# A change to a kernel

A Trainium2 kernel in raw Bass. Each change is traced through the code before it is run; then its result is given, and at the end why.

## The inputs

From the reference program:

~~~python
D_MODEL = 1024
BATCH = 1
SEQ = 256
DEPTH = 2
HEAD_DIM = 64
ROPE_THETA = 10000.0
Q_BLOCK = 128
LN_EPS = 1e-5
A_HEADS = 4
A_KV_RANK = 128
A_IDX_HEADS = 4
A_IDX_DIM = 64
A_TOPK_MAX = 256
B_HEADS = 4
B_BLOCK = 256
B_TOPK_BLOCKS = 3
C_HEADS = 8
C_KV_HEADS = 2
C_WINDOW = 128
N_BRANCH = 3
A_W = A_HEADS * HEAD_DIM
B_W = B_HEADS * HEAD_DIM
C_W = C_HEADS * HEAD_DIM
MIX_W = A_W + B_W + C_W
IN_SIZES = (A_W, A_KV_RANK, A_IDX_HEADS * A_IDX_DIM, A_IDX_DIM, A_IDX_HEADS,
            B_W, B_W, B_W,
            C_W, C_KV_HEADS * HEAD_DIM, C_KV_HEADS * HEAD_DIM,
            N_BRANCH * D_MODEL)
N_IN = sum(IN_SIZES)
N_EXPERTS = 16
N_GROUPS = 4
EXPERTS_PER_GROUP = N_EXPERTS // N_GROUPS
TOP_K = 2
D_EXPERT = 512
DN_ALPHA = (2 * DEPTH) ** 0.25
DN_BETA = (8 * DEPTH) ** -0.25
CHUNK = 64
N_BRANCHES = 3
BRANCH_WIDTH = 512
SB_HEADS = 8
SB_HEAD_DIM = BRANCH_WIDTH // SB_HEADS
CONV_CHANNELS = BRANCH_WIDTH
CONV_WIDTH = 31
GLA_HEADS = 4
GLA_GATE_RANK = 16
def setup_inputs(seed=0):
    out = dict(first_inputs(seed))
    for name, value in second_inputs(seed + 1).items():
        if name != "x":
            out[name + "_2"] = value
    return out
def setup_inputs(seed=0):
    import zlib
    import numpy as np
    out = dict(_drawn_inputs(seed))
    spreads = {}
    factors = {'c_sinks': 4.986, 'conv_ln_b_2': 4.765, 'gla_b_alpha_2': 8.0}
    for name, (base, spread) in spreads.items():
        noise = np.random.default_rng([zlib.crc32(name.encode()), seed]).standard_normal(out[name].shape)
        drawn = base * np.exp(spread * noise) if base else spread * noise
        out[name] = __import__('jax').numpy.asarray(drawn.astype(out[name].dtype))
    for name, factor in factors.items():
        out[name] = (out[name] * factor).astype(out[name].dtype)
    return out
~~~

## The kernel

This version passes the check below. Parts that the changes do not touch are left out, as marked.

~~~python
from contextlib import ExitStack
import concourse.bass as bass
from concourse import mybir
F32 = mybir.dt.float32
F32R = mybir.dt.float32r
I32 = mybir.dt.int32
ALU = mybir.AluOpType
ACT = mybir.ActivationFunctionType
AX = mybir.AxisListType
P = 128
DM = 1024
TT = 2
DEPTH = 2
DH = 64
# ... lines 15 to 27 left out
N_GATE = 3 * DM
# ... lines 29 to 35 left out
S_Q, S_K, S_V, CONV, L_Q, L_K, L_V, L_R, L_LR, GATE2 = 0, 512, 1024, 1536, 2560, 2816, 3072, 3584, 4096, 4112
# ... lines 37 to 56 left out
    def value(self, scale=1, more=0):
        v = self.const * scale + more
        for reg, step in self.terms:
            v = reg * (step * scale) + v
        return v
# ... lines 62 to 64 left out
    def slot(self, n):
        return self.const % n
def plan_mixer1():
    t, s, steps = 4 + 2, 0, []
    def step(kind, n_t=0, n_s=0, **more):
        nonlocal t, s
        steps.append(dict(kind=kind, t=t, s=s, **more))
        t, s = t + n_t, s + n_s
    def gate(n, half):
        step("gate", n=n, half=half)
    groups = [(1, 0), (1, 1), (2, 0), (2, 1), (3, 0), (3, 1), (0, 0), (0, 1)]
    def scores(i):
# ... lines 77 to 90 left out
    for i, (grp, tt) in enumerate(groups):
        here = dict(grp=grp, tt=tt, n=i)
        last = i == len(groups) - 1
# ... lines 94 to 109 left out
    for i, st in enumerate(steps):
# ... lines 111 to 121 left out
def plan_mixer2():
# ... lines 123 to 126 left out
    def step(kind, n_t=0, n_g=0, n_s=0, **more):
        nonlocal t, g, s
        steps.append(dict(kind=kind, t=t, g=g, s=s, **more))
        t, g, s = t + n_t, g + n_g, s + n_s
    def unit():
        k, (what, i, half) = next(units)
        if half == 0:
            fills[what, i] = g
        step("unit", n_g=2 * (half == 0), k=k, what=what, i=i, half=half, fill=fills[what, i])
    def hi():
        nonlocal n_hi
        step("hi", k=n_hi)
        n_hi += 1
    def lo():
        nonlocal n_lo
        step("lo", k=n_lo)
        n_lo += 1
    def take(n):
        nonlocal done
        step("taps", taps=(done, done + n))
        done += n
    def out(what, i):
        step(what + "_out", i=i, fill=fills[what, i])
    def group(kind, i):
        step(kind, n_t={"probs_t": 1 + groups[i][1], "values": 1}.get(kind, 0), n_s=(kind == "scores"),
             grp=groups[i][0], tt=groups[i][1], n=i)
    def plain(taps=0):
        unit()
        hi()
        lo()
        if taps:
            take(taps)
    plain()
    plain()
    out("proj", 1)
    step("conv_u")
    plain()
    step("taps_t", n_t=1)
    plain()
    step("conv_t", n_t=2)
    out("proj", 2)
    plain(3)
    plain(3)
    out("proj", 3)
    plain(3)
# ... lines 172 to 214 stand in the diff
    hi()
# ... lines 216 to 228 stand in the diff
    hi()
    step("gla_out", n_t=2)
    unit()
# ... lines 232 to 243 stand in the diff
    assert next(units, None) is None and done == TAPS and t == 36 and g == 30 and s == S_MIX2
    return steps, t
PLAN2, T_AFTER_MIX2 = plan_mixer2()
def shape_constants():
    import numpy as np
    i = np.arange(P)
# ... lines 250 to 252 left out
    earlier = np.where(k < q, 0.0, NEG)
    zero = np.zeros((P, P))
    inv = (np.float32(1.0) / (np.float32(10000.0) ** (np.arange(0, DH, 2, dtype=np.float32) / np.float32(DH)))).astype(np.float32)
    ang = np.arange(TT * P, dtype=np.float32)[:, None] * inv[None, :]
    cos, sin = np.cos(ang).astype(np.float32), np.sin(ang).astype(np.float32)
    rope = np.concatenate([cos, cos, -sin, sin], axis=1).reshape(TT, P, 4 * DH // 2)
    parts = {
# ... lines 260 to 270 left out
        "chunk_of": (q // 64 == np.arange(2)[None, :]) * 1.0,
    }
    at, n = {}, 0
    for name, a in parts.items():
        at[name] = (n, n + a.shape[1])
        n += a.shape[1]
    return np.concatenate([np.asarray(a, np.float32) for a in parts.values()], axis=1), at
def build(nc, d, const_at, stacks=2):
    d_const, out = d["shape_constants"], d["out_0_dram"]
    n_const = d_const.shape[1]
    with ExitStack() as ctx:
        def sb(name, shape, dt=F32, scope=ctx):
            return scope.enter_context(nc.sbuf_tensor(name, shape, dt))
        def sem(name):
            return ctx.enter_context(nc.semaphore(name))
        g_bank = [ctx.enter_context(nc.psum_tensor(f"g_bank{i}", [P, 512], F32)) for i in range(4)]
        t_bank = [ctx.enter_context(nc.psum_tensor(f"t_bank{i}", [P, 512], F32)) for i in range(2)]
# ... lines 288 to 295 left out
        gains = sb("gains", [P, 2, DM])
# ... lines 297 to 309 left out
        def c(name, a=0, b=None):
            lo, hi = const_at[name]
            return const[:, lo + a:(hi if b is None else lo + b)]
# ... lines 313 to 315 left out
        gate = sb("gate", [P, TT, N_GATE], scope=mix1)
# ... lines 317 to 326 left out
        probs_t = rot[:, :, DM:DM + 512].rearrange("p k (h q) -> p k h q", h=4)
# ... lines 328 to 374 left out
        proj = sb("proj", [P, TT, N_PROJ2], scope=mix2)
        gate2 = sb("gate2", [P, TT, N_GATE], scope=mix2)
        qk_t = sb("qk_t", [P, 8, TT * P], scope=mix2)
        logit = sb("logit", [P, 4, 256], scope=mix2)
        soft = sb("soft", [P, 4, 256], scope=mix2)
        probs_t2 = sb("probs_t2", [P, 2, 4, P], scope=mix2)
        conv_in = sb("conv_in", [P, 4, TAPS - 1 + TT * P], scope=mix2)
        conv_y = sb("conv_y", [P, 4, TT * P], scope=mix2)
        taps = sb("taps", [P, 4, 32], scope=mix2)
        lam = sb("lam", [P, 8], scope=mix2)
        mean_sq8 = sb("mean_sq8", [P, TT, 4], scope=mix2)
        mix_y = gate2[:, :, 0:DM]
        mix_junk = proj[:, 1, 3 * DM:4 * DM]
        gla_gain = proj[:, 0, CONV + 512:CONV + 1024]
        b_alpha = proj[:, 1, CONV + 512:CONV + 768]
        w_alpha = proj[0:16, 1, CONV + 768:CONV + 1024]
# ... lines 391 to 397 stand in the diff
        soft_heads = soft[:, :, :].rearrange("p (t a) n -> p t a n", t=2)
# ... lines 399 to 405 stand in the diff
        merged2 = proj[:, :, 512:512 + DM]
        conv_tmp = gate2[:, 0, N_GATE - 2 * TT * P:N_GATE].rearrange("p (a n) -> p a n", a=2)
        ATTN2 = (0, 1536, 2048)
        mix2.close()
        const_in, x_in, small_in, gains_in, router_in, x_out = (
            sem(n) for n in ("const_in", "x_in", "small_in", "gains_in", "router_in", "x_out"))
        landed = [sem(f"landed{i}") for i in range(2 * RING)]
        fences = {e: sem(f"fence_{i}") for i, e in enumerate(
            (nc.sync.engine, nc.scalar.engine, nc.vector.engine, nc.tensor.engine, nc.gpsimd.engine))}
        credits = sem("credits")
        hi_ready, lo_ready, w_used = sem("hi_ready"), sem("lo_ready"), sem("w_used")
        g_free = [sem(f"g_free{i}") for i in range(4)]
        t_ready, s_ready, s_free = sem("t_ready"), sem("s_ready"), sem("s_free")
        t_free = [sem(f"t_free{i}") for i in range(2)]
        xt_hi_ready, xt_ready, x_ready = sem("xt_hi_ready"), sem("xt_ready"), sem("x_ready")
        qkv_ready, lat_t_ready, kv_lat_ready, rot_ready, rot_t_ready = (
            sem(n) for n in ("qkv_ready", "lat_t_ready", "kv_lat_ready", "rot_ready", "rot_t_ready"))
        kv_lat_done, returned = sem("kv_lat_done"), sem("returned")
        relu_ready, chosen_ready, max_ready, probs_ready, probs_t_ready, attn_ready = (
            sem(n) for n in ("relu_ready", "chosen_ready", "max_ready", "probs_ready", "probs_t_ready", "attn_ready"))
        gate_ready, merged_ready, var_ready, rstd_ready, out_ready, row_out = (
            sem(n) for n in ("gate_ready", "merged_ready", "var_ready", "rstd_ready", "out_ready", "row_out"))
        router_split, aff_ready, in_grp_ready, rounds_ready, onehot_ready, onehot_t_ready, comb_slot_ready = (
            sem(n) for n in ("router_split", "aff_ready", "in_grp_ready", "rounds_ready", "onehot_ready",
                             "onehot_t_ready", "comb_slot_ready"))
        xg_hi_ready, xg_ready, silu_ready, hid_ready, hid_hi_ready, hid_t_ready, y_hi_ready, y_ready = (
            sem(n) for n in ("xg_hi_ready", "xg_ready", "silu_ready", "hid_ready", "hid_hi_ready", "hid_t_ready",
                             "y_hi_ready", "y_ready"))
        (square_ready, normed_ready, up_silu_ready, ffn_hid_ready, ffn_hi_ready, ffn_t_ready, proj_ready, conv_u_ready,
         conv_in_ready, taps_ready, qk_t_ready, logit_ready, soft_ready, log_w_ready, stick_ready, probs_t2_ready,
         branch_ready, conv_y_ready, conv_mid_ready, lr_t_ready, alpha_in_ready, alpha_soft_ready, log_alpha_ready,
         gla_q_ready, decay_ready, k_dec_ready, state_ready, merged2_ready, gate2_ready, pad_ready, mixer_in, alpha_in) = (
            sem(n) for n in (
                "square_ready", "normed_ready", "up_silu_ready", "ffn_hid_ready", "ffn_hi_ready", "ffn_t_ready",
                "proj_ready", "conv_u_ready", "conv_in_ready", "taps_ready", "qk_t_ready", "logit_ready", "soft_ready",
# ... lines 441 to 447 stand in the diff
            return (2 * u.const + h) % (2 * RING)
        def half_of(ring, u, h):
            hs = half_slot(u, h)
            return ring[:, hs // 2, (hs % 2) * HALF:(hs % 2 + 1) * HALF]
        def unit_is_used(eng, u):
            eng.wait_ge(w_used, u.value(2, 2 * RING + 2))
        def half_is_split(u, h):
            nc.tensor.wait_ge(lo_ready, u.value(2, 2 * RING + 1 + h))
        def split_hi(u, h):
# ... lines 457 to 459 left out
            nc.scalar.activation(half_of(w_hi, u, h), half_of(w_raw, u, h), ACT.Copy).then_inc(hi_ready, 1)
# ... lines 461 to 469 left out
        def mm3(dst, a_hi, a_lo, b_hi, b_lo, first, last):
            nc.tensor.matmul(dst, a_hi, b_hi, start=first, stop=False)
            nc.tensor.matmul(dst, a_hi, b_lo, start=False, stop=False)
            return nc.tensor.matmul(dst, a_lo, b_hi, start=False, stop=last)
# ... lines 474 to 476 left out
        def t_wait(t):
            nc.tensor.wait_ge(t_free[t.slot(2)], t.turn(2).value(1, 1))
            return t_bank[t.slot(2)]
# ... lines 480 to 504 left out
        def act_xt(t, quads, batches=None):
            for i, (tt, kq) in enumerate(batches or xt_batches(range(TT), range(quads))):
                nc.scalar.wait_ge(t_ready, (t + i).value(1, 1))
                nc.scalar.activation(xt_hi[:, 4 * kq:4 * kq + 4, tt * P:(tt + 1) * P],
                                     t_bank[(t + i).slot(2)][:, :].rearrange("p (a b) -> p a b", a=4),
                                     ACT.Copy).then_inc(xt_hi_ready, 1)
        def dve_xt(t, n, quads, batches=None, each=False):
            for i, (tt, kq) in enumerate(batches or xt_batches(range(TT), range(quads))):
                nc.vector.wait_ge(xt_hi_ready, (n + i).value(1, 1))
                nc.vector.tensor_tensor(xt_lo[:, 4 * kq:4 * kq + 4, tt * P:(tt + 1) * P],
                                        t_bank[(t + i).slot(2)][:, :].rearrange("p (a b) -> p a b", a=4),
                                        xt_hi[:, 4 * kq:4 * kq + 4, tt * P:(tt + 1) * P].bitcast(F32),
                                        ALU.subtract).then_inc(t_free[(t + i).slot(2)], 1)
# ... lines 518 to 527 left out
        def layer_norm(src, dst, norm, gain, bias, gains_at, times=1):
# ... lines 529 to 538 left out
            for tt in range(TT):
# ... lines 540 to 544 left out
                dve.tensor_tensor(dst[:, tt, :], dst[:, tt, :], bias, ALU.add).then_inc(row_ready, 1)
# ... lines 546 to 570 left out
        def fence(eng):
            eng.sem_inc(fences[eng.engine], 1)
# ... lines 573 to 613 left out
        def _(sp):
            sp.dma_start(const[:, :], d_const).then_inc(const_in, 16)
            sp.dma_start(x[:, :, :], d["x"].rearrange("a (t p) n -> p (a t) n", p=P)).then_inc(x_in, 16)
            def load(u, src, n=512, k=4):
                s = u.slot(RING)
                dst = w_raw[:, s, :].rearrange("p (k n) -> p k n", k=k)[:, :, 0:n]
                for h in range(2):
# ... lines 621 to 624 left out
                    sp.dma_start(dst[:, a:a + k // 2, :], src[:, a:a + k // 2, :]).then_inc(landed[hs], 16)
                    sp.sem_inc(landed[hs], 16)
# ... lines 627 to 667 left out
            if stacks == 2:
# ... lines 669 to 707 left out
                for h in range(AHEAD):
                    sp.wait_ge(lo_ready, end.value(2, 1 + h))
                    sp.sem_inc(landed[half_slot(end, h)], 32)
# ... lines 711 to 718 left out
        def _(pool):
            pool.dma_start(w_router[:, :, :], d["router_w"].rearrange("(k p) n -> p k n", p=P)).then_inc(router_in, 16)
            pool.dma_start(b_router[:, :], d["router_b"].rearrange("(a n) -> a n", a=1).to_broadcast([P, NE])).then_inc(router_in, 16)
# ... lines 722 to 777 left out
        def _(act):
# ... lines 779 to 785 left out
            def experts(at_r, rnd):
                def run(part, g):
                    count = plus(At(0, (rnd, 16)), 0, g, 4)
                    for what, e, half, place in walk(part, at_r, g):
# ... lines 790 to 817 left out
                        else:
                            act.wait_ge(s_ready, plus(at_r["s"], 0, g, 1).value(1, 1))
                            act.activation(y_hi[:, bass.ds(g, 1), :], s_bank[:, :].unsqueeze(1), ACT.Copy).then_inc(y_hi_ready, 1)
# ... lines 821 to 823 left out
            with act.Fori(0, DEPTH) as l:
# ... lines 825 to 828 left out
                for blk in range(5):
# ... lines 830 to 833 left out
                    for tt in range(TT):
                        b = (f + (2 * blk + tt)).slot(4)
                        act.activation(qkv[:, tt, blk * 512:blk * 512 + n], g_bank[b][:, 0:n], ACT.Copy).then_inc(g_free[b], 1)
                    act.drain().then_inc(qkv_ready, 1)
                    if blk == 0:
                        for tt in range(TT):
                            act.wait_ge(t_ready, (t + (4 + tt)).value(1, 1))
                            act.activation(lat_t[:, tt, :], t_bank[tt][:, 0:P], ACT.Copy).then_inc(t_free[tt], 1)
# ... lines 842 to 845 left out
                    if blk == 4:
                        act.wait_ge(kv_lat_done, l + 1)
                        for tt in range(TT):
                            b = (f + (10 + tt)).slot(4)
                            act.activation(kv_lat[:, tt, :], g_bank[b][:, 0:P], ACT.Copy).then_inc(g_free[b], 1)
                        act.drain().then_inc(kv_lat_ready, 1)
                for st in PLAN1:
                    kind = st["kind"]
                    if kind == "rt":
                        tf = t + st["t"]
                        act.wait_ge(t_ready, tf.value(1, 1))
                        act.activation(rot_t[:, 2 * st["j"]:2 * st["j"] + 2, :],
                                       t_bank[tf.slot(2)][:, :].rearrange("p (a b) -> p a b", a=2), ACT.Copy).then_inc(t_free[tf.slot(2)], 1)
                        if st["j"] == 7:
                            act.drain().then_inc(rot_t_ready, 1)
                    elif kind == "gate":
# ... lines 862 to 864 left out
                        if half:
                            unit_is_used(act, u + k)
                            for tt in range(TT):
                                b = (f + (12 + 2 * n + tt)).slot(4)
                                act.activation(gate[:, tt, n * 512:(n + 1) * 512], g_bank[b][:, :], ACT.Tanh, scale=0.5).then_inc(g_free[b], 1)
# ... lines 870 to 889 left out
                    elif kind == "probs_t":
                        for kt in range(1 + st["tt"]):
                            tf = t + (st["t"] + kt)
                            act.wait_ge(t_ready, tf.value(1, 1))
                            act.activation(probs_t[:, kt, :, :], t_bank[tf.slot(2)][:, :].rearrange("p (h q) -> p h q", h=4),
                                           ACT.Copy).then_inc(t_free[tf.slot(2)], 1)
# ... lines 896 to 905 left out
                act.activation(router_t[:, :], s_bank[0:NE, 0:TT * P], ACT.Copy).then_inc(s_free, 1)
# ... lines 907 to 909 left out
                act.activation(aff[:, :, :], t_bank[tf.slot(2)][:, 0:TT * NE].rearrange("p (a b) -> p a b", a=TT),
                               ACT.Sigmoid).then_inc(t_free[tf.slot(2)], 1)
# ... lines 912 to 922 left out
            for l in range(DEPTH):
                first, mixer, second = layer2(l, done)
                def in_root(i, n, junk):
# ... lines 926 to 929 left out
                    act.sem_inc(square_ready, 1)
# ... lines 931 to 935 left out
                def hand_over(i, n, u_last, fills, junk, factor, t_next, split):
                    act.activation(root_of[:, :], c("ones", 0, 1), ACT.Sqrt)
                    for tt in range(TT):
# ... lines 939 to 944 left out
                        for nb in range(2):
                            act.activation(junk[:, nb * 512:(nb + 1) * 512], g_bank[fills[tt][nb].slot(4)][:, :], ACT.Square,
                                           scale=DM ** -0.5 / factor, accum_out=mean_sq[:, tt, nb:nb + 1])
# ... lines 948 to 955 left out
                def feed_forward(at, i, n, w, t_next):
# ... lines 957 to 966 left out
                    def hid_t(tj, b=0):
                        for tt in range(TT):
                            tf = tj + tt
                            act.wait_ge(t_ready, tf.value(1, 1))
                            act.activation(ffn_t_hi[:, b, :, tt * P:(tt + 1) * P], t_bank[tf.slot(2)][:, 0:256].rearrange("p (a b) -> p a b", a=2),
                                           ACT.Copy).then_inc(ffn_hi_ready, 1)
# ... lines 973 to 999 left out
                def proj_out(i, fill):
                    blk = PROJ2_ORDER[i]
                    unit_is_used(act, u + UNITS2.index(("proj", i, 1)))
                    for tt in range(TT):
                        b = (f + (fill + tt)).slot(4)
                        act.activation(proj[:, tt, blk * 512:(blk + 1) * 512], g_bank[b][:, :],
                                       {4: ACT.Sigmoid, 7: ACT.Silu}.get(blk, ACT.Copy),
                                       scale=rstd_in[:, tt:tt + 1]).then_inc(g_free[b], 1)
# ... lines 1008 to 1017 left out
                for st in PLAN2:
# ... lines 1019 to 1023 left out
                    elif kind == "lr_out":
                        unit_is_used(act, u + UNITS2.index(("lr", 0, 0)))
                        b = (f + st["fill"]).slot(4)
                        act.activation(lr_t[:, :], g_bank[b][0:16, 0:TT * P], ACT.Copy).then_inc(g_free[b], 1)
                        act.drain().then_inc(lr_t_ready, 1)
                        act.sem_inc(g_free[(f + (st["fill"] + 1)).slot(4)], 1)
                    elif kind == "taps_t":
                        tf = t + st["t"]
                        act.wait_ge(t_ready, tf.value(1, 1))
                        act.activation(taps[:, :, :], t_bank[tf.slot(2)][:, 0:P].rearrange("p (c t) -> p c t", c=4),
                                       ACT.Copy).then_inc(t_free[tf.slot(2)], 1)
                        act.drain().then_inc(taps_ready, 1)
                    elif kind == "conv_t":
                        act.wait_ge(pad_ready, l + 1)
                        for tt in range(TT):
                            tf = t + (st["t"] + tt)
                            act.wait_ge(t_ready, tf.value(1, 1))
                            act.activation(conv_in[:, :, TAPS - 1 + tt * P:TAPS - 1 + (tt + 1) * P],
                                           t_bank[tf.slot(2)][:, :].rearrange("p (c n) -> p c n", c=4), ACT.Copy).then_inc(t_free[tf.slot(2)], 1)
                        act.drain().then_inc(conv_in_ready, 1)
                    elif kind == "qk":
                        for j in range(4):
                            tf = t + (st["t"] + j)
                            act.wait_ge(t_ready, tf.value(1, 1))
                            act.activation(qk_t[:, 2 * j:2 * j + 2, :], t_bank[tf.slot(2)][:, :].rearrange("p (a b) -> p a b", a=2),
                                           ACT.Copy).then_inc(t_free[tf.slot(2)], 1)
                        act.drain().then_inc(qk_t_ready, 1)
                        act.preload_act_table_set("natural_log_exp_and_others")
                    elif kind == "gate_out":
# ... lines 1053 to 1055 left out
                        unit_is_used(act, u + UNITS2.index(("gate", n, 1)))
                        for tt in range(TT):
                            b = (f + (st["fill"] + tt)).slot(4)
                            act.activation(gate2[:, tt, n * 512:(n + 1) * 512], g_bank[b][:, :], ACT.Tanh,
                                           scale=rstd_half[:, tt:tt + 1]).then_inc(g_free[b], 1)
                        act.drain().then_inc(gate2_ready, 1)
                    elif kind == "soft":
# ... lines 1063 to 1066 left out
                    elif kind == "stick":
# ... lines 1068 to 1071 left out
                    elif kind == "probs_t":
                        for kt in range(1 + st["tt"]):
                            tf = t + (st["t"] + kt)
                            act.wait_ge(t_ready, tf.value(1, 1))
                            act.activation(probs_t2[:, kt, :, :], t_bank[tf.slot(2)][:, :].rearrange("p (h q) -> p h q", h=4),
                                           ACT.Copy).then_inc(t_free[tf.slot(2)], 1)
# ... lines 1078 to 1080 left out
                    elif kind == "conv_norm":
                        act_root(At(4 + 5, (l, 11)))
                        act.wait_ge(conv_mid_ready, l + 1)
                        act.activation(proj[:, :, ATTN2[1]:ATTN2[1] + 512], proj[:, :, ATTN2[1]:ATTN2[1] + 512], ACT.Silu)
                        act.drain().then_inc(conv_ready, 1)
                    elif kind == "alpha":
                        act.preload_act_table_set("natural_log_exp_and_others")
                        act.wait_ge(alpha_in_ready, l + 1)
                        soft_tail(log_alpha.rearrange(flat), log_tmp)
                        act.drain().then_inc(alpha_soft_ready, 1)
                    elif kind == "gla_q":
                        tf = t + st["t"]
                        act.wait_ge(t_ready, tf.value(1, 1))
                        act.activation(lin_qt[:, :, :], t_bank[tf.slot(2)][:, :].rearrange("p (h n) -> p h n", h=2), ACT.Copy,
                                       scale=DH ** -0.5).then_inc(t_free[tf.slot(2)], 1)
                        act.drain().then_inc(gla_q_ready, 1)
                    elif kind == "decay":
                        tf = t + st["t"]
                        act.wait_ge(t_ready, tf.value(1, 1))
                        act.activation(decay.rearrange(flat), t_bank[tf.slot(2)][:, :], ACT.Exp).then_inc(t_free[tf.slot(2)], 1)
                        tf = t + (st["t"] + 1)
# ... lines 1102 to 1108 stand in the diff
                act_xt(t + T_AFTER_MIX2, 2, LATE_BRANCHES)
                for k in range(6):
                    ahead(u + 29, k)
                    if k == 4:
                        act_xt(t + (T_AFTER_MIX2 + 4), 2, MERGED[0])
                ahead(u + 35)
# ... lines 1115 to 1120 left out
        def _(pe):
            pe.sem_inc(w_used, 2 * RING)
            pe.sem_inc(credits, 1)
# ... lines 1124 to 1334 left out
            for l in range(DEPTH):
# ... lines 1336 to 1359 left out
                def feed_forward(at, i, w, n_xt):
                    u, f, t, s0 = at["u"], at["g"], at["t"], at["s"]
                    q0 = At(w * FB, (l, 2 * FB))
                    def gate_up(uj, sj, halves=(0, 1)):
# ... lines 1364 to 1377 left out
                        if halves[-1] == 1:
                            pe.sem_inc(s_ready, 1)
# ... lines 1380 to 1424 left out
                for st in PLAN2:
# ... lines 1426 to 1508 left out
                    elif kind == "gla_q":
                        pe.wait_ge(proj_ready, 8 * l + 6)
                        bank = t_wait(t + st["t"])
                        for a in range(4):
                            h2, tt = a // 2, a % 2
                            last = pe.transpose(bank[:, a * P:(a + 1) * P], proj[:, tt, L_Q + h2 * P:L_Q + (h2 + 1) * P], ident)
                        last.then_inc(t_ready, 1)
                    elif kind == "decay":
# ... lines 1517 to 1522 left out
                        for h2 in range(2):
                            for tt in range(TT):
                                a = h2 * 4 + tt * 2
                                last = pe.matmul(bank[:, a:a + 2], log_alpha[:, tt, h2 * P:(h2 + 1) * P], c("chunk_of"), start=True, stop=True)
                        last.then_inc(t_ready, 1)
                    elif kind == "states":
                        pe.wait_ge(k_dec_ready, l + 1)
                        pe.wait_ge(proj_ready, 8 * l + 7)
                        tt = st["half"]
# ... lines 1532 to 1539 stand in the diff
                        for tt in range(TT):
                            bank = t_wait(t + (st["t"] + tt))
                            pe.wait_ge(state_ready, 4 * l + (2 * tt + 2))
# ... lines 1543 to 1550 stand in the diff
                for i, (tt, j) in enumerate(LATE_BRANCHES):
                    br = BRANCH2_ORDER[1 + j]
                    bank = t_wait(t + (T_AFTER_MIX2 + i))
                    for j in range(4):
                        last = pe.transpose(bank[:, j * P:(j + 1) * P], proj[:, tt, ATTN2[br] + j * P:ATTN2[br] + (j + 1) * P], ident)
                    last.then_inc(t_ready, 1)
                def merged_quads(blk):
# ... lines 1558 to 1563 left out
                for blk in range(2):
                    for j, br in enumerate(BRANCH2_ORDER):
# ... lines 1566 to 1606 left out
        def _(dve):
            dve.sem_inc(lo_ready, 2 * RING)
            for b in g_free + t_free:
                dve.sem_inc(b, 1)
            dve.sem_inc(s_free, 1)
            dve.sem_inc(x_ready, 1)
            dve.sem_inc(row_ready, TT)
            dve.sem_inc(hid_ready, 2)
            dve.sem_inc(ffn_hid_ready, 1)
            dve.sem_inc(normed_ready, 1)
            dve.sem_inc(credits, 2)
# ... lines 1618 to 1624 left out
            def rope(src, lo, heads):
                dst = rot[:, :, lo:lo + heads * DH].rearrange("p t (h d) -> p t h d", d=DH)
# ... lines 1627 to 1653 left out
            with dve.Fori(0, DEPTH) as l:
# ... lines 1655 to 1681 left out
                for st in PLAN1_VECTOR:
# ... lines 1683 to 1685 left out
                    elif kind == "index":
# ... lines 1687 to 1691 left out
                        dve.sem_inc(s_free, 1)
# ... lines 1693 to 1702 left out
                        for tt in st["tiles"]:
# ... lines 1704 to 1740 left out
                    elif kind == "values":
# ... lines 1742 to 1755 left out
                        dve.drain().then_inc(t_free[tf.slot(2)], 1)
                        dve.sem_inc(attn_ready, 1)
# ... lines 1758 to 1806 left out
                dve.tensor_copy(n_grp[:, :], t_bank[tf.slot(2)][:, 2 * NG:3 * NG]).then_inc(t_free[tf.slot(2)], 1)
# ... lines 1808 to 1844 left out
                with dve.Fori(0, R) as r:
                    at_r = in_round(l, done + r)
                    rnd = done + r
                    def run(part, g):
                        count = plus(At(0, (rnd, 16)), 0, g, 4)
                        for what, e, half, place in walk(part, at_r, g):
# ... lines 1851 to 1860 left out
                            elif what == "gather":
                                first_count = plus(At(0, (rnd, 8)), 1 if part == "start" else 3, g, 2)
                                for i in range(2):
                                    tf = place + i
                                    dve.wait_ge(xg_hi_ready, (first_count + i).value())
                                    dve.tensor_tensor(xg_lo[:, 4 * i:4 * i + 4, :], t_bank[tf.slot(2)][:, :].rearrange("p (a b) -> p a b", a=4),
                                                      xg_hi[:, 4 * i:4 * i + 4, :].bitcast(F32), ALU.subtract).then_inc(t_free[tf.slot(2)], 1)
# ... lines 1868 to 1871 left out
                            elif what == "hid_t":
                                dve.wait_ge(hid_hi_ready, count.value(1, e + 1))
                                dve.tensor_tensor(hid_t_lo[:, e % 2, :, :], t_bank[place.slot(2)][:, :].rearrange("p (a b) -> p a b", a=4),
                                                  hid_t_hi[:, e % 2, :, :].bitcast(F32), ALU.subtract).then_inc(t_free[place.slot(2)], 1)
# ... lines 1876 to 1896 left out
            for l in range(DEPTH):
                first, mixer, second = layer2(l, done)
                def norm_in(dst, layer, i, tt):
                    dve.wait_ge(pre_in, 48 * layer + (16 * i + 16))
                    dve.drain()
                    for kq in range(2):
                        cols = slice(kq * 512, (kq + 1) * 512)
                        dve.tensor_tensor(dst[:, tt, cols], x[:, tt, cols], gains[:, 0, cols], ALU.mult).then_inc(normed_ready, 1)
# ... lines 1905 to 1911 left out
                def hand_over(i, n, sq, u_last, dst, fills, factor, times, nxt, split):
                    dve.wait_ge(post_in, 48 * l + (16 * i + 16))
                    for tt in range(TT):
                        def scaled(nb):
                            cols = slice(nb * 512, (nb + 1) * 512)
                            b = fills[tt][nb].slot(4)
                            dve.tensor_tensor(dst[:, tt, cols], g_bank[b][:, :], gains[:, 1, cols], ALU.mult).then_inc(g_free[b], 1)
# ... lines 1919 to 1944 left out
                def feed_forward(at, n, sq, i, w, nxt):
# ... lines 1946 to 1952 left out
                    def hidden(q, banks=s_tiles):
# ... lines 1954 to 1958 left out
                        if banks is s_tiles:
                            dve.sem_inc(s_free, 1)
                    def hid_t(tj, q, b=0):
                        for tt in range(TT):
# ... lines 1963 to 1965 left out
                            dve.tensor_tensor(ffn_t_lo[:, b, :, part], t_bank[tf.slot(2)][:, 0:256].rearrange("p (a b) -> p a b", a=2),
                                              ffn_t_hi[:, b, :, part].bitcast(F32), ALU.subtract).then_inc(t_free[tf.slot(2)], 1)
# ... lines 1968 to 1971 left out
                    for fill in range(4):
                        dve.sem_inc(g_free[(f + fill).slot(4)], 1)
# ... lines 1974 to 2010 left out
                for st in PLAN2:
# ... lines 2012 to 2022 left out
                    elif kind == "scores":
# ... lines 2024 to 2032 left out
                        dve.sem_inc(logit_ready, 1)
# ... lines 2034 to 2052 left out
                    elif kind == "values":
# ... lines 2054 to 2059 left out
                        dve.drain().then_inc(t_free[tf.slot(2)], 1)
                        dve.sem_inc(branch_ready, 1)
                    elif kind == "conv_back":
                        dve.drain()
                        for tt in range(TT):
                            tf = t + (st["t"] + tt)
                            dve.wait_ge(t_ready, tf.value(1, 1))
                            dve.bn_stats(stats[:, tt, 0:6], t_bank[tf.slot(2)][:, :])
# ... lines 2068 to 2074 left out
                        for tt in range(TT):
                            tf = t + (st["t"] + tt)
                            dve.scalar_tensor_tensor(out=proj[:, tt, ATTN2[1]:ATTN2[1] + 512], in0=t_bank[tf.slot(2)][:, :], scalar=mean_var[:, tt, 0:1],
                                                     in1=conv_row[:, 0:512], op0=ALU.subtract, op1=ALU.mult).then_inc(t_free[tf.slot(2)], 1)
                    elif kind == "conv_norm":
                        dve.wait_ge(rstd_ready, At(4 + 5, (l, 11)).value(1, 1))
                        dve.drain()
                        for tt in range(TT):
                            part = proj[:, tt, ATTN2[1]:ATTN2[1] + 512]
# ... lines 2084 to 2086 left out
                    elif kind == "alpha":
                        dve.wait_ge(alpha_in, 48 * l + 48)
                        for tt in range(TT):
                            tf = t + (st["t"] + tt)
                            dve.wait_ge(t_ready, tf.value(1, 1))
                            dve.scalar_tensor_tensor(out=log_alpha[:, tt, :], in0=t_bank[tf.slot(2)][:, 0:256], scalar=rstd_in[:, tt:tt + 1], in1=b_alpha,
                                                     op0=ALU.mult, op1=ALU.add).then_inc(t_free[tf.slot(2)], 1)
                        dve.drain().then_inc(alpha_in_ready, 1)
                    elif kind == "alpha_end":
                        dve.wait_ge(alpha_soft_ready, l + 1)
                        la = log_alpha.rearrange(flat)
                        dve.scalar_tensor_tensor(out=la, in0=la, scalar=0.0, in1=log_tmp, op0=ALU.min, op1=ALU.subtract)
                        dve.drain()
                        dve.tensor_scalar(la, la, 1.0 / 16.0, None, ALU.mult)
                        dve.drain().then_inc(log_alpha_ready, 1)
                    elif kind == "k_dec":
# ... lines 2103 to 2135 stand in the diff
                        dve.reciprocal(mean_sq8[:, :, :], mean_sq8[:, :, :]).then_inc(var_ready, 1)
                        dve.wait_ge(rstd_ready, At(4 + 4, (l, 11)).value(1, 1))
                        dve.wait_ge(proj_ready, 8 * l + 8)
                        for tt in range(TT):
                            dve.tensor_tensor(gla_o[:, tt, :].rearrange("p (h n) -> p h n", h=4), gla_o[:, tt, :].rearrange("p (h n) -> p h n", h=4),
                                              mean_sq8[:, tt, :].unsqueeze(2).to_broadcast([P, 4, P]), ALU.mult)
                        dve.drain()
                        for tt in range(TT):
                            dve.tensor_tensor(gla_o[:, tt, :], gla_o[:, tt, :], gla_gain, ALU.mult)
                        dve.drain()
                        for tt in range(TT):
                            dve.tensor_tensor(proj[:, tt, ATTN2[2]:ATTN2[2] + 512], gla_o[:, tt, :], proj[:, tt, L_R:L_R + 512], ALU.mult)
# ... lines 2148 to 2150 left out
                for pad in (30, 31):
                    dve.sem_inc(g_free[(f + pad).slot(4)], 1)
                for blk in range(2):
                    for j, br in enumerate(BRANCH2_ORDER):
# ... lines 2155 to 2158 left out
                        for tt in range(TT):
# ... lines 2160 to 2162 left out
                            tmp = gla_o[:, tt, :]
# ... lines 2164 to 2194 left out
~~~

## The check

Each version is built for the chip and then run in the instruction-level simulator with its race detector on. The run must end, and the outputs must be finite and agree with the reference within bounds. A version can fail by a data race, a semaphore race, a deadlock, NaN or inf, wrong values, a read of memory that it has not written, or a refusal by the build. The simulator fills memory that was never written with NaN and refuses most reads of bytes that still belong to an earlier tile.

## Change 1, to the kernel above

~~~diff
--- before.py
+++ after.py
@@ -172,43 +172,25 @@
     step("qk", n_t=4)
     plain(3)
     out("proj", 4)
-    group("scores", 0)
-    group("soft", 0)
-    take(1)
-    unit()
-    hi()
-    group("scan", 0)
-    group("stick", 0)
-    lo()
-    unit()
-    hi()
-    lo()
-    group("probs_t", 0)
-    for i, what in enumerate((("proj", 5), ("proj", 6), None), 1):
+    for i, (what, taps) in enumerate(((("lr", 0), 1), (("proj", 5), 1), (("proj", 6), 1), (("gate", 0), 1))):
         group("scores", i)
         group("soft", i)
-        take(1)
+        take(taps)
         unit()
         hi()
         group("scan", i)
         group("stick", i)
-        group("values", i - 1)
-        if i == 1:
-            out("lr", 0)
-        if what:
-            out(*what)
+        if i:
+            group("values", i - 1)
+        out(*what)
         lo()
-        unit()
-        hi()
-        lo()
+        if i == 0:
+            plain(1)
+        plain()
         group("probs_t", i)
-    out("gate", 0)
-    unit()
-    hi()
-    lo()
-    take(2)
+    plain(2)
+    out("proj", 7)
     group("values", 3)
-    out("proj", 7)
     step("alpha", n_t=2)
     unit()
     step("alpha_end")
@@ -216,13 +198,13 @@
     lo()
     take(1)
     step("gla_q", n_t=1)
-    plain()
+    plain(1)
     out("gate", 1)
     step("decay", n_t=2)
     step("k_dec")
     plain(2)
     step("states", n_t=2, half=0)
-    plain(2)
+    plain(3)
     out("gate", 2)
     step("states", n_t=2, half=1)
     plain(2)
@@ -232,12 +214,11 @@
     lo()
     take(3)
     out("gate", 3)
-    plain(3)
+    plain()
     step("conv_back", n_t=2)
     plain()
     step("conv_norm")
     out("gate", 4)
-    plain()
     step("branches_t", n_t=2)
     plain()
     out("gate", 5)
@@ -391,7 +372,7 @@
         conv_row = gains[:, 1, :]
         flat = "p a b -> p (a b)"
         taps_raw = probs_t2[0:32, 0, :, :].rearrange(flat)
-        state = qk_t[:, :, :].rearrange("p (c h) n -> p c h n", c=4)
+        state = qk_t[:, :, 0:P].rearrange("p (c h) n -> p c h n", c=4)
         k_dec = logit[:, :, :].rearrange("p (t c) n -> p t c n", t=TT)
         logits = (logit[:, :, :].rearrange("p (t a) n -> p t a n", t=2),
                   proj[:, :, CONV:CONV + 512].rearrange("p t (a n) -> p t a n", a=2))
@@ -399,7 +380,7 @@
         log_alpha = soft[:, 0:2, :]
         decay = soft[:, 2:4, :]
         log_tmp = logit[:, 0:2, :].rearrange(flat)
-        kv_new = probs_t2[:, 1, :, :].rearrange(flat)
+        gla_sq = soft[:, :, :].rearrange("p (t a) n -> p t (a n)", t=TT)
         lin_qt = gains[:, 0, 0:512].rearrange("p (h n) -> p h n", h=2)
         lr_t = sb("lr_t", [16, TT * P], scope=mix2)
         gla_o = logit[:, :, :].rearrange("p (t a) n -> p t (a n)", t=TT)
@@ -441,7 +422,7 @@
                 "log_w_ready", "stick_ready", "probs_t2_ready", "branch_ready", "conv_y_ready", "conv_mid_ready",
                 "lr_t_ready", "alpha_in_ready", "alpha_soft_ready", "log_alpha_ready", "gla_q_ready", "decay_ready",
                 "k_dec_ready", "state_ready", "merged2_ready", "gate2_ready", "pad_ready", "mixer_in", "alpha_in"))
-        conv_ready = sem("conv_ready")
+        conv_ready, decay_k_ready, gla_sq_ready = sem("conv_ready"), sem("decay_k_ready"), sem("gla_sq_ready")
         pre_in, post_in, gla_ready, row_ready = sem("pre_in"), sem("post_in"), sem("gla_ready"), sem("row_ready")
         router_t_ready, comb_ready = sem("router_t_ready"), sem("comb_ready")
         def half_slot(u, h):
@@ -1102,7 +1083,19 @@
                         act.wait_ge(t_ready, tf.value(1, 1))
                         act.activation(lam[:, :], t_bank[tf.slot(2)][:, 0:8], ACT.Exp).then_inc(t_free[tf.slot(2)], 1)
                         act.drain().then_inc(decay_ready, 1)
+                    elif kind == "k_dec":
+                        act.wait_ge(decay_k_ready, l + 1)
+                        for tt in range(TT):
+                            for c2 in range(2):
+                                act.activation(k_dec[:, tt, c2, :], decay[:, tt, :], ACT.Copy, scale=c("chunk_of", c2, c2 + 1))
+                        act.drain().then_inc(k_dec_ready, 1)
                     elif kind == "gla_out":
+                        for tt in range(TT):
+                            tf = t + (st["t"] + tt)
+                            act.wait_ge(t_ready, tf.value(1, 1))
+                            act.activation(gla_sq[:, tt, :], t_bank[tf.slot(2)][:, :], ACT.Square)
+                            act.activation(gla_o[:, tt, :], t_bank[tf.slot(2)][:, :], ACT.Copy).then_inc(t_free[tf.slot(2)], 1)
+                            act.drain().then_inc(gla_sq_ready, 1)
                         act.activation(root_of[:, :], c("ones", 0, 1), ACT.Sqrt)
                         act.wait_ge(var_ready, At(4 + 4, (l, 11)).value(1, 1))
                         act.activation(mean_sq8[:, :, :], mean_sq8[:, :, :], ACT.Sqrt).then_inc(rstd_ready, 1)
@@ -1532,8 +1525,10 @@
                         for c2 in range(2):
                             bank = t_wait(t + (st["t"] + c2))
                             for h2 in range(2):
-                                last = pe.matmul(bank[:, h2 * 256:(h2 + 1) * 256], k_dec[:, tt, c2, h2 * P:(h2 + 1) * P],
-                                                 proj[:, tt, L_V + h2 * 256:L_V + (h2 + 1) * 256], start=True, stop=True)
+                                for v in range(2):
+                                    last = pe.matmul(bank[64 * v:64 * v + 64, h2 * P:(h2 + 1) * P],
+                                                     k_dec[:, tt, c2, h2 * P + 64 * v:h2 * P + 64 * v + 64],
+                                                     proj[:, tt, L_V + (2 * h2 + v) * P:L_V + (2 * h2 + v + 1) * P], start=True, stop=True)
                             last.then_inc(t_ready, 1)
                     elif kind == "gla_out":
                         pe.wait_ge(gla_q_ready, l + 1)
@@ -1543,8 +1538,10 @@
                             for c2 in range(2):
                                 for h2 in range(2):
                                     a = tt * P + c2 * 64
-                                    last = pe.matmul(bank[64 * c2:64 * c2 + 64, h2 * 256:(h2 + 1) * 256], lin_qt[:, h2, a:a + 64],
-                                                     state[:, 2 * tt + c2, h2, :], start=True, stop=True)
+                                    for v in range(2):
+                                        last = pe.matmul(bank[64 * c2:64 * c2 + 64, (2 * h2 + v) * P:(2 * h2 + v + 1) * P],
+                                                         lin_qt[64 * v:64 * v + 64, h2, a:a + 64],
+                                                         state[64 * v:64 * v + 64, 2 * tt + c2, h2, :], start=True, stop=True)
                             last.then_inc(t_ready, 1)
                 pe.wait_ge(gla_ready, l + 1)
                 pe.wait_ge(conv_ready, l + 1)
@@ -2103,33 +2100,23 @@
                         dve.wait_ge(decay_ready, l + 1)
                         dve.wait_ge(proj_ready, 8 * l + 6)
                         dve.tensor_tensor(decay, decay, proj[:, :, L_K:L_K + 256], ALU.mult)
-                        dve.drain()
-                        for tt in range(TT):
-                            for c2 in range(2):
-                                dve.tensor_scalar(k_dec[:, tt, c2, :], decay[:, tt, :], c("chunk_of", c2, c2 + 1), None, ALU.mult)
-                        dve.drain().then_inc(k_dec_ready, 1)
+                        dve.drain().then_inc(decay_k_ready, 1)
                     elif kind == "states":
-                        block_mask = c("chunk_of").unsqueeze(1).unsqueeze(3).to_broadcast([P, 2, 2, P])
                         for ch in range(2 * st["half"], 2 * st["half"] + 2):
                             tf = t + (st["t"] + ch % 2)
-                            dst = state[:, 0, :, :].rearrange("p h (v n) -> p h v n", v=2) if ch == 0 else kv_new.rearrange("p (h v n) -> p h v n", h=2, v=2)
+                            kv = t_bank[tf.slot(2)][:, 0:256].rearrange("p (h n) -> p h n", h=2)
                             dve.wait_ge(t_ready, tf.value(1, 1))
-                            dve.tensor_tensor(dst, t_bank[tf.slot(2)][:, :].rearrange("p (h v n) -> p h v n", h=2, v=2), block_mask, ALU.mult)\
-                               .then_inc(t_free[tf.slot(2)], 1)
-                            dve.drain()
+                            if ch == 0:
+                                dve.tensor_copy(state[:, 0, :, :], kv)
                             for h2 in range(2) if ch else ():
                                 dve.scalar_tensor_tensor(out=state[:, ch, h2, :], in0=state[:, ch - 1, h2, :], scalar=lam[:, h2 * 4 + ch:h2 * 4 + ch + 1],
-                                                         in1=kv_new[:, h2 * 256:(h2 + 1) * 256], op0=ALU.mult, op1=ALU.add)
-                            dve.drain().then_inc(state_ready, 1)
+                                                         in1=kv[:, h2, :], op0=ALU.mult, op1=ALU.add)
+                            dve.drain().then_inc(t_free[tf.slot(2)], 1)
+                            dve.sem_inc(state_ready, 1)
                     elif kind == "gla_out":
                         for tt in range(TT):
-                            tf = t + (st["t"] + tt)
-                            dve.wait_ge(t_ready, tf.value(1, 1))
-                            dve.tensor_copy(gla_o[:, tt, :], t_bank[tf.slot(2)][:, :]).then_inc(t_free[tf.slot(2)], 1)
-                            dve.drain()
-                            dve.tensor_tensor(kv_new, gla_o[:, tt, :], gla_o[:, tt, :], ALU.mult)
-                            dve.drain()
-                            dve.tensor_reduce(mean_sq8[:, tt, :], kv_new.rearrange("p (h n) -> p h n", h=4), AX.X, ALU.add)
+                            dve.wait_ge(gla_sq_ready, TT * l + (tt + 1))
+                            dve.tensor_reduce(mean_sq8[:, tt, :], gla_sq[:, tt, :].rearrange("p (h n) -> p h n", h=4), AX.X, ALU.add)
                         dve.drain()
                         dve.tensor_scalar(mean_sq8[:, :, :], mean_sq8[:, :, :], 1.0 / 128.0, RMS_EPS, ALU.mult, ALU.add)
                         dve.drain()
~~~

### Trace

1. The hunks, in order.
 - Plan, attention part: steps reordered; the `lr` and `gate 0` outs each move to a loop trip. Touches unit, hi/lo, taps and g/t/s numbering.
 - Plan, GLA and tail: tap counts move, and one `plain()` before `branches_t` goes.
 - `state` becomes [P,4,2,128] over the low half of each `qk_t` row.
 - `kv_new` goes; `gla_sq` is [P,2,512] over all of `soft`.
 - Semaphores `decay_k_ready`, `gla_sq_ready` are new.
 - ScalarE: new `k_dec` arm; `gla_out` evacuates PSUM to `gla_sq` and `gla_o`.
 - TensorE: `states` writes [64,128] blocks; `gla_out` contracts 64 rows per head.
 - VectorE: `k_dec`, `states`, `gla_out` shortened.

2. Do the plan asserts still hold? Before the hunk the printed steps use 7 units (2+1+1+2+1), then `plain(3)` makes 8. They fill `proj` 1 to 4, so the iterator must start past `proj 0`. New numbering: i=0 takes 9 (lr), 10, 11; i=1 takes 12, 13; i=2 takes 14, 15; i=3 takes 16, 17; `plain(2)` 18; alpha 19; before `gate 1` out 20; then 21, 22, 23; `gla_out` 24; tail 25, 26, 27. The old plan also ends at 27. Taps: 12 before, then 4+1+2+1+1+2+3+2+3 = 19, total 31; the old sum from the hunk on is 4+2+1+2+2+2+3+3 = 19. The t and s steps are the same set, in the same order. The asserts hold.

3. Does any `out` precede its units? The pairs are proj5 = 10,11; proj6 = 12,13; gate0 = 14,15; proj7 = 16,17; gate1 = 18,19; gate2 = 20,21; gate3 = 22,23; gate4 = 24,25; gate5 = 26,27. `out("proj",5)` comes after unit 12, `gate 0` after 16, `proj 7` after 18, `gate 1` after 20, `gate 2` after 22, `gate 3` after 24, `gate 4` after 26. Every out follows both halves, and `fills` has its key.

4. Can a late out starve the four g banks? A fill takes two, so fill n needs fill n-2 released. Unit 10 needs proj4, released before the loop. Unit 12 needs lr, out in i=0. Unit 18 needs gate0, out in i=3. Unit 20 needs proj7, unit 24 gate2, unit 26 gate3; each release stands earlier in the plan. No cycle arises. `proj_ready` still reaches 6, 7 and 8 before `gla_q`, `states` and the VectorE product with `L_R`, since the proj order is unchanged.

5. Are hi and lo displaced against units? Each unit still pairs with one `hi` and one `lo`; at `gla_out` the `hi` again runs one ahead of the unit, as before. The running difference is the same at every unit, so the weight ring sees the same sequence.

6. Does `branches_t` overwrite transposed input that a unit still needs? Old: unit 26 before it, 27 after. New: `plain()` after `conv_back` is 26, then `branches_t`, then 27. The deleted `plain()` is offset by the extra unit taken earlier, so the position matches.

7. Moved outs and their buffers: `gate 0` writes `gate2[:, :, 0:512]`. The scratch `conv_tmp` sits in the last 512 columns of `gate2[:, 0]`, owned by gate 5, whose out follows all taps. `lr_t` is its own buffer. No clash.

8. `k_dec` on ScalarE. `act.wait_ge(decay_k_ready, l + 1)` meets `dve.drain().then_inc(decay_k_ready, 1)`, one per layer, behind the in-place product. The four Copies take a [P,1] `scale`, a pointer operand the Trainium skill allows for an ACTIVATE. They write `logit`, which holds `log_tmp`; its reader is VectorE `alpha_end`, drained before `decay_k_ready`. TensorE `states` waits `k_dec_ready`, raised on the drain. VectorE does not wait for ScalarE here beyond `decay_ready` and `proj_ready`, raised earlier. Closed.

9. `states` shapes. lhsT `k_dec[:, tt, c2, h2*P+64v : +64]` is [128,64], rhs is [128,128], output `bank[64v:64v+64, h2*P:(h2+1)*P]` is [64,128]. For h2=1, v=1: keys 192:256, values `L_V+384:L_V+512`, which is head 3 on both. The four matmuls fill columns 0:256 on all partitions, exactly what `kv` reads. Every matmul is `start=True` and accumulates nothing, so a bit cleared by its neighbour does no harm.

10. Recurrence on VectorE. ch=0 copies; ch=1..3 compute `state[ch-1]*lam + kv`, with `lam[:, h2*4+ch]` indexed by key partition in `h2`, which is 64v+d in the new layout. The only PSUM tensor input is `kv`, within the one-PSUM-input limit. A drain ends each chunk, so ch=1 does not read ch=0 stale, and it also carries `t_free`. `state_ready` reaches 4l+2 and 4l+4, the values TensorE waits for. `state` covers scores data in `qk_t`; the TensorE reads of that precede the `t_ready` VectorE waits on.

11. `gla_out` matmul. lhsT `lin_qt[64v:64v+64, h2, a:a+64]` and rhs `state[64v:64v+64, 2tt+c2, h2, :]` start on the same partition. Output is `bank[64*c2 : +64, (2*h2+v)*P : +P]`; all eight blocks fill the bank. The old block-diagonal product gave the same columns.

12. Does the v loop put two row tiles into one bank? Yes: v=0 uses rows 0 to 63 and v=1 rows 64 to 127, both writing the same bank and partitions in different columns, with no wait between. The Trainium skill's PSUM page warns that TensorE writes from different row tiles into one bank × quadrant can collide on silicon. It also says matmuls start and complete in program order. Whether the simulator flags this on one engine's queue is not shown. This stays an open risk.

13. ScalarE evacuation. Square and Copy both read `t_bank`, and `t_free` rides on the Copy. ScalarE is strict FIFO in the skill and the Square is ahead, so its read precedes the release. Each bank is released once per turn, as VectorE did before. The drain raises `gla_sq_ready`; VectorE waits `TT*l+(tt+1)`: 1, 2, then 3, 4.

14. Overwrites there. `gla_sq[:,0]` covers `log_alpha`, last read by the decay matmuls; `gla_sq[:,1]` covers `decay`, last read by ScalarE's own drained `k_dec`. `gla_o` covers `k_dec`, last read by `states`, ahead of the `gla_out` matmuls that raise the awaited `t_ready`. VectorE's later reads of `gla_o` follow both `gla_sq_ready` waits. The reduce sums 128 values per head, scaled by 1/128 as before. In the next layer `soft` is rewritten after `var_ready`.

15. Weighing. The counts, layouts, aliases and handshakes all close. The riskiest new access is the row-tiled `gla_out` write to one bank; the line nearest to closing it is `last.then_inc(t_ready, 1)`, since no reader starts before the last matmul. Only a row-tile conflict check could break it. The forecast is a pass.

Verdict before the run: it passes the check (chance of passing: 73 in 100).

### Result

The version failed with a data race.

~~~text
PsumBankConflict: PSUM bank conflict (core 0): PE WRITE(t_bank0) and the earlier PE WRITE(t_bank0) both use PSUM bank 4, partitions 0-31, and nothing orders them: the earlier instruction is PE instruction #6219 and engine PE is only synchronized with PE instructions through #6190. PSUM collision: two Tensor Engine matmuls from different row tiles (stationary operands at SBUF partitions 0 and 64, tiling mode 64x64) write the same PSUM bank quadrant (partitions 0-63 and 0-63) without ordering. The PE array runs different row tiles of one tiling mode concurrently; on trn2 this is NRT error 1004 (PSUM_COLLISION) at 4 or more fp32 columns per matmul and silently wrong sums at 1-2 columns.
Prior Instruction I-12013 :  PE Matmult wait:S[state_ready]>=2 out=[dt.float32@t_bank0_set:[[512, 64], [1, 128]]] in=[dt.float32@qk_t_set:[[2048, 64], [1, 128]], dt.float32@gains_set:[[2048, 64], [1, 64]]] start_tensor_calc=True stop_tensor_calc=True tile_size=(64, 64) tile_position=(0, 0) 
Current Instruction I-12014 :  PE Matmult out=[dt.float32@t_bank0_set+128:[[512, 64], [1, 128]]] in=[dt.float32@qk_t_set+131072:[[2048, 64], [1, 128]], dt.float32@gains_set+131072:[[2048, 64], [1, 64]]] start_tensor_calc=True stop_tensor_calc=True tile_size=(64, 64) tile_position=(64, 0) 
~~~

## Trying a fix

Step 12 found it: the two `v` matmuls of `gla_out`, I-12013 at tile_position (0, 0) and I-12014 at (64, 0), both write `t_bank0`, partitions 0 to 63. A repair must make the `v=1` matmuls wait for completion of the `v=0` ones within each bank.

~~~diff
--- before.py
+++ after.py
@@ -424,4 +424,5 @@
                 "k_dec_ready", "state_ready", "merged2_ready", "gate2_ready", "pad_ready", "mixer_in", "alpha_in"))
         conv_ready, decay_k_ready, gla_sq_ready = sem("conv_ready"), sem("decay_k_ready"), sem("gla_sq_ready")
+        gla_row_ready = sem("gla_row_ready")
         pre_in, post_in, gla_ready, row_ready = sem("pre_in"), sem("post_in"), sem("gla_ready"), sem("row_ready")
         router_t_ready, comb_ready = sem("router_t_ready"), sem("comb_ready")
@@ -1536,11 +1537,14 @@
                             bank = t_wait(t + (st["t"] + tt))
                             pe.wait_ge(state_ready, 4 * l + (2 * tt + 2))
-                            for c2 in range(2):
-                                for h2 in range(2):
-                                    a = tt * P + c2 * 64
-                                    for v in range(2):
+                            for v in range(2):
+                                for c2 in range(2):
+                                    for h2 in range(2):
+                                        a = tt * P + c2 * 64
                                         last = pe.matmul(bank[64 * c2:64 * c2 + 64, (2 * h2 + v) * P:(2 * h2 + v + 1) * P],
                                                          lin_qt[64 * v:64 * v + 64, h2, a:a + 64],
                                                          state[64 * v:64 * v + 64, 2 * tt + c2, h2, :], start=True, stop=True)
+                                if v == 0:
+                                    last.then_inc(gla_row_ready, 1)
+                                    pe.wait_ge(gla_row_ready, TT * l + (tt + 1))
                             last.then_inc(t_ready, 1)
                 pe.wait_ge(gla_ready, l + 1)
~~~

Each bank now gets four matmuls from row 0, a wait on the fourth one's completion, then four from row 64. `gla_row_ready` rises once per `tt`, so the awaited values are 1, 2, then 3, 4, and its only increment precedes each wait. Blocks and values stay the same. The remaining risks are a limit on semaphores and a second fault in the new ScalarE handovers, which this early failure may have hidden; neither looks likely. Chance of passing: 85 in 100.

The patched version passed the check.

The run confirms that a wait on the fourth `v=0` matmul of each bank clears the conflict; the patched version was not run on a chip. It cures the fault and keeps the 64-row contraction, giving up overlap of the two row tiles in a bank. "A repair must make the `v=1` matmuls wait" is false: going back to a block-diagonal `state` and contracting all 128 rows, which leaves one row tile, would also do, and so would writing the two `v` halves to different banks. With the new compact `state` and `lin_qt` as it is, contracting all 128 rows would add two heads together.

## Why change 1 failed

The deciding rule is in the Trainium skill's PSUM page: different row tiles may not write one bank and quadrant at once; disjoint columns do not help, and software must order them. Before the change `gla_out` contracted all 128 rows against a block-diagonal `state`, so only one row tile existed.

A chip would be harmed: the page records error 1004 at four or more fp32 columns; here each matmul writes 128.

The trace in hindsight. Step 12 found the place and the rule, then left it as "an open risk" because the checker's behaviour on one queue "is not shown". Step 15 then forecast a pass and named `last.then_inc(t_ready, 1)` as nearest to closing it, but that line orders readers only, not two writers. Program order was offered as comfort, though the PSUM page names this very TensorE pair and puts the ordering on software, and the TensorE page says row tiles run concurrently. The printed slices give start partitions 0 and 64 and one `bank`; that was enough.

Step 11 passed the same slices by checking only partition match and columns.

The shapes of step 9 show that `states` does not share the fault: it contracts all 128 rows, and v moves only the column tile.

Step 5's "as before" holds, since the lines `hi()`, `step("gla_out", n_t=2)`, `unit()` are unchanged. Its claim that the running difference is the same at every unit does not: by the numbering of step 2 the early `hi` now belongs to unit 24, and in the old plan to unit 23. Step 7's claim that gate 5's out "follows all taps" holds, since the last taps come before `conv_back`.

To carry over. When a full-height matmul is split into pieces that start at different SBUF partitions, check whether two unordered pieces write the same PSUM bank and quadrant; disjoint columns and a semaphore on the last piece do not separate them.
